# A change to a kernel

A Trainium2 kernel in raw Bass. Each change is traced through the code before it is run; then its result is given, and at the end why.

## The inputs

From the reference program:

~~~python
D_MODEL = 1024
BATCH = 1
SEQ = 512
DEPTH = 1
DEC_BATCH = 1
DEC_SEQ = 1024
PAST_LEN = 128
H_RET = 8
DK_RET = 64
DV_RET = 64
RET_CHUNK = 128
H_MLA = 4
MLA_Q_RANK = 256
MLA_KV_RANK = 128
MLA_NOPE = 128
MLA_ROPE = 64
MLA_V = 128
Q_BLOCK = 128
ROPE_BASE = 10000.0
D_MIX = H_RET * DV_RET + H_MLA * MLA_V
D_IN = 2 * H_RET * DK_RET + 2 * H_RET * DV_RET + MLA_Q_RANK + MLA_KV_RANK + MLA_ROPE
N_GROUPS = 4
EXPERTS_PER_GROUP = 8
N_EXPERTS = N_GROUPS * EXPERTS_PER_GROUP
TOP_K = 2
D_EXPERT = 512
MOE_BLOCK = 128
EPS = 1e-6
kernel_name = 'hymba_retnet_mla_hmoe_encoder'
_drawn_inputs = setup_inputs
def setup_inputs(seed: int = 0) -> dict:
    key = jax.random.key(seed)
    ks = jax.random.split(key, 20)
    f32 = jnp.float32
    nrm = lambda k, shape, scale: jax.random.normal(k, shape, f32) * scale
    base_decay = -(5.0 + jnp.arange(H_RET, dtype=f32)) * math.log(2.0)
    return {
        'x_prompt': nrm(ks[0], (BATCH, SEQ, D_MODEL), 1.0),
        'x_sample': nrm(ks[1], (DEC_BATCH, DEC_SEQ, D_MODEL), 1.0),
        'g_mix': 1.0 + nrm(ks[2], (DEPTH, D_MODEL), 0.01),
        'w_in': nrm(ks[3], (DEPTH, D_MODEL, D_IN), D_MODEL ** -0.5),
        'ret_log_decay': base_decay[None, None, :] + nrm(ks[4], (DEPTH, 2, H_RET), 0.1),
        'ret_gn_g': 1.0 + nrm(ks[5], (DEPTH, H_RET * DV_RET), 0.01),
        'mla_q_norm_g': 1.0 + nrm(ks[6], (DEPTH, MLA_Q_RANK), 0.01),
        'w_q_up': nrm(ks[7], (DEPTH, MLA_Q_RANK, H_MLA * (MLA_NOPE + MLA_ROPE)), MLA_Q_RANK ** -0.5),
        'mla_kv_norm_g': 1.0 + nrm(ks[8], (DEPTH, MLA_KV_RANK), 0.01),
        'w_kv_up': nrm(ks[9], (DEPTH, MLA_KV_RANK, H_MLA * (MLA_NOPE + MLA_V)), MLA_KV_RANK ** -0.5),
        'w_out': nrm(ks[10], (DEPTH, D_MIX, D_MODEL), D_MIX ** -0.5),
        'g_ffn': 1.0 + nrm(ks[11], (DEPTH, D_MODEL), 0.01),
        'w_router_group': nrm(ks[12], (DEPTH, D_MODEL, N_GROUPS), D_MODEL ** -0.5),
        'w_router_expert': nrm(ks[13], (DEPTH, D_MODEL, N_EXPERTS), D_MODEL ** -0.5),
        'w_exp_gate': nrm(ks[14], (DEPTH, N_EXPERTS, D_MODEL, D_EXPERT), D_MODEL ** -0.5),
        'w_exp_up': nrm(ks[15], (DEPTH, N_EXPERTS, D_MODEL, D_EXPERT), D_MODEL ** -0.5),
        'w_exp_down': nrm(ks[16], (DEPTH, N_EXPERTS, D_EXPERT, D_MODEL), D_EXPERT ** -0.5),
        'g_final': 1.0 + nrm(ks[17], (D_MODEL,), 0.01),
    }
def setup_inputs(seed=0):
    import zlib
    import numpy as np
    out = dict(_drawn_inputs(seed))
    spreads = {}
    factors = {'g_mix': 3.03,
     'ret_gn_g': 5.763,
     'mla_q_norm_g': 8.0,
     'mla_kv_norm_g': 7.256,
     'g_ffn': 3.097,
     'g_final': 5.744}
    for name, (base, spread) in spreads.items():
        noise = np.random.default_rng([zlib.crc32(name.encode()), seed]).standard_normal(out[name].shape)
        drawn = base * np.exp(spread * noise) if base else spread * noise
        out[name] = __import__('jax').numpy.asarray(drawn.astype(out[name].dtype))
    for name, factor in factors.items():
        out[name] = (out[name] * factor).astype(out[name].dtype)
    return out
~~~

## The kernel

This version passes the check below. Parts that the changes do not touch are left out, as marked.

~~~python
from contextlib import ExitStack
import numpy as np
import concourse.bass as bass
from concourse import mybir
F32 = mybir.dt.float32
F32R = mybir.dt.float32r
BF16 = mybir.dt.bfloat16
I32 = mybir.dt.int32
U32 = mybir.dt.uint32
ALU = mybir.AluOpType
ACT = mybir.ActivationFunctionType
AX = mybir.AxisListType
P = 128
D = 1024
KD = D // P
SEQS = ((0, 4), (4, 8))
TILES = 12
TOK = TILES * P
HR, DR = 8, 64
RW = HR * DR
HM, NOPE, ROPE, VD = 4, 128, 64, 128
QRANK, KVRANK = 256, 128
CW = QRANK + KVRANK + ROPE
# ... lines 24 to 26 left out
M_W = 1536
W_QN, W_KT, W_VT, W_QR, W_CAT = 0, 1024, 1536, 2048, 2560
class Steps:
    def __init__(self, eng, sem, per):
        self.eng, self.sem, self.per, self.base, self.n = eng, sem, per, 0, 0
# ... lines 32 to 44 left out
    for half in (0, 1):
        body(0, half, False)
    with eng.Fori(1, tiles // 2 - 1) as r:
        for half in (0, 1):
            body(r, half, False)
    for half in (0, 1):
        body(tiles // 2 - 1, half, half == 1)
def settle_waits(eng, tick):
    eng.sem_inc(tick, 1)
def three_passes(pe, out, st_hi, st_lo, mv_hi, mv_lo, first, last):
    pe.matmul(out, st_hi, mv_hi, start=first, stop=False)
    pe.matmul(out, st_hi, mv_lo, start=False, stop=False)
    return pe.matmul(out, st_lo, mv_hi, start=False, stop=last)
# ... lines 58 to 64 left out
def phase_sem(nc, sems, name):
    sems.append(nc.alloc_semaphore(name))
    return sems[-1]
def phase_project(nc, x_all, w_in, g_mix, g_q, g_kv, rope, ident_d, log_decay, gn_g, dist_d, index_d, span_d, mid, mixT, w_cat, absorb, shared):
    with ExitStack() as ctx:
        def sb(name, shape, dt=F32):
            return ctx.enter_context(nc.sbuf_tensor("a_" + name, shape, dt))
# ... lines 72 to 75 left out
        NST = 6
# ... lines 77 to 82 left out
        late = sb("late", [P, NST, 512])
# ... lines 84 to 95 left out
        ident = sb("ident", [P, P])
        g_col, eps = sb("g_col", [P, KD]), sb("eps", [P, 1])
        index, rate, wk = sb("index", [P, 4]), sb("rate", [P, 2, HR]), sb("wk", [P, 2, HR])
        rate2, dec = sb("rate2", [P, HR]), sb("dec", [P, HR])
        ssq, root, rstd = sb("ssq", [P, N]), sb("root", [P, N]), sb("rstd", [P, N])
# ... lines 101 to 106 left out
        gate = [late[:, i] for i in range(2)]
# ... lines 108 to 110 left out
        junk = early[:, 0:512].bitcast(BF16)
# ... lines 112 to 130 left out
        s_sq, s_root, s_rstd = sem("sq"), sem("root"), sem("rstd")
# ... lines 132 to 138 left out
        s_ps, s_sc, s_o, s_osq, s_var, s_ort, s_rs, s_nrm = (
            sem(n) for n in ("ps", "sc", "o", "osq", "var", "ort", "rs", "nrm"))
# ... lines 141 to 149 left out
        for first, tiles in SEQS:
# ... lines 151 to 572 left out
        def _(dve):
# ... lines 574 to 584 left out
            def invert(t):
                one = slice(t, t + 1)
# ... lines 587 to 597 left out
            def rotate(n, src):
# ... lines 599 to 601 left out
                one = rstd[:, t:t + 1]
# ... lines 603 to 632 left out
            def scan(t, part):
# ... lines 634 to 636 left out
                for i in due:
                    _, rows, a, b = scan_steps[i]
# ... lines 639 to 692 left out
            def latent(t):
# ... lines 694 to 697 left out
                one = rstd[:, t:t + 1]
# ... lines 699 to 714 left out
                both = c_tok[:, CW - DR:CW + DR].rearrange("p (a d) -> p a d", a=2)
# ... lines 716 to 795 left out
def out_piece(shared, table, k, c):
    first = table[k][c] * 512
    return shared[:, first:first + 512]
def phase_latent(nc, mid, w_cat, w_out, rope, ident_d, mixT, absorb, shared):
    SCALE = float(NOPE + ROPE) ** -0.5
    with ExitStack() as ctx:
        def sb(name, shape, dt=F32):
            return ctx.enter_context(nc.sbuf_tensor("c_" + name, shape, dt))
# ... lines 804 to 806 left out
        ident = sb("ident", [P, P])
        angles = sb("angles", [P, TILES, 2, DR])
        work, late = sb("work", [P, 4096]), sb("late", [P, 3, 512])
# ... lines 810 to 813 left out
        v_hi, v_lo = sb("v_hi", [P, TILES, P], F32R), sb("v_lo", [P, TILES, P], F32R)
# ... lines 815 to 817 left out
        pT3_hi, pT3_lo = sb("pT_hi", [P, 8, 512], F32R), sb("pT_lo", [P, 8, 512], F32R)
# ... lines 819 to 829 left out
        pt = ctx.enter_context(nc.psum_tensor("c_pt", [P, 1024], F32))
        po = ctx.enter_context(nc.psum_tensor("c_po", [P, 512], F32))
# ... lines 832 to 845 left out
        s_pt, s_phi, s_plo = sem("pt"), sem("phi"), sem("plo")
        s_o, s_oev, s_ost = sem("o"), sem("oev"), [sem("ost0"), sem("ost1")]
        groups = [(0, h, 0) for h in range(HM)] + [(1, h, b) for h in range(HM) for b in (1, 2)]
        NG_ = len(groups)
        units = [(s, h, b, j) for s, h, b in groups for j in range(4)]
        NU = len(units)
        halves = [SEQS[s][1] // 4 for s, _, _, _ in units]
        done = [sum(halves[:u]) for u in range(NU + 1)]
# ... lines 854 to 873 left out
        def _(sp):
# ... lines 875 to 878 left out
            def load_out(i):
# ... lines 880 to 884 left out
                first = RW + i * P if i < HM else (i - HM) * P
                sp.dma_start(o_raw[i % 2], w_out[first:first + P, :]).then_inc(s_oraw[i % 2], 16)
            def keep_out(g):
                _, h, b = groups[g]
# ... lines 889 to 923 left out
        def _(pool):
            for t in range(TILES):
                pool.wait_ge(s_chi, t + 1)
                cols = slice(t * P, (t + 1) * P)
# ... lines 928 to 935 left out
        def _(pe):
# ... lines 937 to 950 left out
            def queries(g):
                _, h, b = groups[g]
# ... lines 953 to 958 left out
                cols = slice(b * 512, (b + 1) * 512)
# ... lines 960 to 964 left out
            def rotary(n):
# ... lines 966 to 975 left out
                for j in range(2):
                    for k in range(2):
                        cols = slice((2 * n + j) * P, (2 * n + j + 1) * P)
# ... lines 979 to 999 left out
            def fold(h, c):
# ... lines 1001 to 1007 left out
                rows = slice(W_VT + h * P, W_VT + (h + 1) * P)
                cols = slice(c * 512, (c + 1) * 512)
                three_passes(pe, pz[:], w_hi[:, rows], w_lo[:, rows], w_hi[:, cols], w_lo[:, cols],
                             True, True).then_inc(s_f, 1)
            def scores(u):
                s, h, b, j = units[u]
                g = u // 4
                first, tiles = SEQS[s]
# ... lines 1016 to 1019 left out
                pe.wait_ge(s_clo, first + tiles)
# ... lines 1021 to 1030 left out
            def transposes(u, part):
                pe.wait_ge(s_pn, u + 1)
                for i, c in list(enumerate(banks(u)))[part]:
                    if bank_free(u, i):
                        pe.wait_ge(s_plo, bank_free(u, i))
                    else:
                        pe.wait_ge(s_aev, 4)
                    for k in range(4):
                        ins = pe.transpose(pt[:, c * 512 + k * P:c * 512 + (k + 1) * P],
                                           pn_sb[u % 2][:, (4 * i + k) * P:(4 * i + k + 1) * P], ident[:])
                    ins.then_inc(s_pt, 1)
            def weigh(g, part):
                s, h, b = groups[g]
                first, tiles = SEQS[s]
                pe.wait_ge(s_plo, done[4 * g + 4])
                if g:
                    pe.wait_ge(s_oev, g)
                else:
                    pe.wait_ge(s_turn, 1)
                pe.wait_ge(s_vlo, 1 if s == 0 else 3)
                for k in range(4 * part, 4 * part + 4):
# ... lines 1052 to 1057 stand in the diff
                elif u in (3, 5, 7, 9):
                    turn((u + 1) // 2)
                elif u in (4, 6):
# ... lines 1061 to 1096 left out
            for u in range(NU):
                if u + 2 < NU:
# ... lines 1099 to 1101 left out
                if u >= 4 and u % 4 == 0:
                    weigh(u // 4 - 1, 0)
                transposes(u, slice(0, 1))
                if u > 4 * HM and u % 4 == 0:
                    aside(u + 1)
# ... lines 1107 to 1114 stand in the diff
                act.wait_ge(s_ct[t % 3], 16 * (t // 3 + 1))
                cols = slice(t * P, (t + 1) * P)
                x3 = stage[t % 3].rearrange("p (k i) -> p k i", k=4)
                nc.scalar.copy(cq_hi[:, :, cols], x3[:, 0:2, :])
                nc.scalar.copy(key_hi[:, :, cols], x3[:, 2:4, :]).then_inc(s_chi, 1)
# ... lines 1120 to 1123 left out
            def take_values(b):
                act.wait_ge(s_v, 2 * b + 1)
                nc.scalar.copy(v_hi[:, 4 * b:4 * b + 4, :].rearrange("p t d -> p (t d)"),
# ... lines 1127 to 1149 left out
            def split_mix(k):
                act.wait_ge(s_oraw[k % 2], 16 * (k // 2 + 3))
                act.wait_ge(s_q, 11 if k == 0 else 12)
                if k >= 2:
                    act.wait_ge(s_f, 8)
                for c in range(2):
                    ins = nc.scalar.copy(out_piece(shared, OUT_HI, k, c), o_raw[k % 2][:, c * 512:(c + 1) * 512])
                ins.then_inc(s_ohi, 1)
# ... lines 1158 to 1162 left out
            def expo(u):
# ... lines 1164 to 1169 left out
                one = slice(u % 2, u % 2 + 1)
                nc.scalar.activation(p_sb[u % 2][:, 0:S], ps[u % 2][:, 0:S], ACT.Exp, bias=nmax[:, one],
                                     accum_out=total[:, one]).then_inc(s_exp, 1)
            def take_hi(u, part):
                g, j = u // 4, u % 4
                for i, c in list(enumerate(banks(u)))[part]:
                    act.wait_ge(s_pt, done[u] + i + 1)
                    if g:
                        act.wait_ge(s_o, weighed[g] - (1 if g > HM and i == 0 else 0))
# ... lines 1179 to 1181 left out
            def take_out(g):
                act.wait_ge(s_o, weighed[g + 1])
                if g >= 2:
                    act.wait_ge(s_ost[g % 2], 16 * (g // 2))
                nc.scalar.copy(oT[:, g % 2, :], po[:]).then_inc(s_oev, 1)
            def prepare(u):
# ... lines 1188 to 1206 left out
                elif u in (10, 11):
                    take_queries(u - 6)
                elif u in (12, 14):
# ... lines 1210 to 1217 stand in the diff
                elif u % 4 == 1 and 21 <= u <= 41:
                    take_fold((u - 17) // 8, (u - 17) // 4 % 2)
                elif u == 16:
# ... lines 1221 to 1247 left out
            for u in range(NU):
                if u + 1 < NU:
# ... lines 1250 to 1252 left out
                take_hi(u, slice(0, 1))
                if u > 4 * HM and u % 4 == 0:
                    aside(u + 1)
                if u >= 4 and u % 4 == 0:
# ... lines 1257 to 1262 stand in the diff
            def take_m(c):
                cols = slice(c * 512, (c + 1) * 512)
                dve.wait_ge(s_mhi, c + 1)
                nc.vector.scalar_tensor_tensor(out=m_lo[:, cols], in0=pt[:, cols], scalar=SCALE,
                                               in1=m_hi[:, cols].bitcast(F32), op0=ALU.mult,
                                               op1=ALU.subtract).then_inc(s_mlo, 1)
            def take_values(b):
                dve.wait_ge(s_v, 2 * b + 2)
                nc.vector.tensor_copy(v_lo[:, 4 * b:4 * b + 4, :].rearrange("p t d -> p (t d)"),
# ... lines 1272 to 1276 left out
            def rotate(n):
# ... lines 1278 to 1294 left out
                nc.vector.tensor_tensor(rot[:, n % 2, :, :, DR:2 * DR], part1, part2, ALU.add).then_inc(s_rot, 1)
# ... lines 1296 to 1303 left out
            def split_mix(k):
                dve.wait_ge(s_ohi, HM + k + 1)
                for c in range(2):
                    ins = nc.vector.tensor_tensor(out_piece(shared, OUT_LO, k, c), o_raw[k % 2][:, c * 512:(c + 1) * 512],
                                                  out_piece(shared, OUT_HI, k, c).bitcast(F32), ALU.subtract)
                ins.then_inc(s_olo, 1)
# ... lines 1310 to 1318 left out
            def normalize(u):
                S = SEQS[units[u][0]][1] * P
                one = slice(u % 2, u % 2 + 1)
                dve.wait_ge(s_exp, u + 1)
                nc.vector.reciprocal(share[:, one], total[:, one]).then_inc(s_share, 1)
                dve.wait_ge(s_share, u + 1)
                if u >= 2:
                    dve.wait_ge(s_pt, done[u - 1])
                nc.vector.tensor_scalar(pn_sb[u % 2][:, 0:S], p_sb[u % 2][:, 0:S], share[:, one], None,
                                        ALU.mult).then_inc(s_pn, 1)
            def take_lo(u):
                j = u % 4
                for i, c in enumerate(banks(u)):
                    dve.wait_ge(s_phi, done[u] + i + 1)
                    nc.vector.tensor_tensor(pT3_lo[:, 4 * i:4 * i + 4, j * P:(j + 1) * P],
                                            pt[:, c * 512:(c + 1) * 512].rearrange("p (k i) -> p k i", k=4),
                                            pT3_hi[:, 4 * i:4 * i + 4, j * P:(j + 1) * P].bitcast(F32),
                                            ALU.subtract).then_inc(s_plo, 1)
            def prepare(u):
# ... lines 1338 to 1357 left out
                elif u % 4 == 0 and 20 <= u <= 40:
                    take_queries(u // 4 + 1)
                if u % 4 == 0 and 16 <= u <= 44:
# ... lines 1361 to 1368 stand in the diff
                                    ALU.subtract).then_inc(s_wlo, 1)
            dve.wait_ge(s_whi, 2)
            nc.vector.tensor_tensor(w_lo[:, W_VT:W_QR], w_raw[:, 0:512], w_hi[:, W_VT:W_QR].bitcast(F32),
# ... lines 1372 to 1388 left out
            for u in range(NU):
                normalize(u)
                if u:
                    take_lo(u - 1)
                if u + 2 < NU:
# ... lines 1394 to 1404 stand in the diff
def raw_span(j):
    return slice(2048 * (j % 2), 2048 * (j % 2 + 1))
KB = 1024
SHARED_WORDS, SPLIT_WORDS, PLAIN_WORDS = 16384, 11264, 25536
class Map:
# ... lines 1410 to 1424 left out
    def add(self, shape, dt=F32):
# ... lines 1426 to 1431 left out
class Experts:
    def __init__(self, shared, split, plain, sem):
# ... lines 1434 to 1436 left out
        self.xT_hi, self.xT_lo = halves.add([P, D], F32R), halves.add([P, D], F32R)
        self.hT_hi, self.hT_lo = halves.add([P, FE], F32R), halves.add([P, FE], F32R)
        place = Map(plain, 84 * KB)
        self.raw = place.at([P, 3, 4096], F32, 0)
        self.y_sb = [place.at([P, D], F32, (48 + 4 * i) * KB) for i in range(2)]
        self.xg = [place.at([P, D], F32, (56 + 4 * i) * KB) for i in range(2)]
        self.act_g, self.h_sb = place.at([P, FE], F32, 80 * KB), place.at([P, FE], F32, 82 * KB)
        sb = place.add
# ... lines 1445 to 1451 stand in the diff
        self.spare = sb([P, 1], I32)
        self.blocks = sb([1, 2, NBLK], I32)
        self.n_pairs = sb([1, 2], I32)
# ... lines 1455 to 1458 left out
        self.s_gate, self.s_up, self.s_y = sem("gate"), sem("up"), sem("y")
# ... lines 1460 to 1462 left out
    def upper(self, eng, j, n, moved=False):
# ... lines 1464 to 1468 left out
        cols = raw_span(j)
        eng.copy(self.w_hi[j // 2][:, cols], self.source(j, moved)).then_inc(self.s_whi[j], 1)
    def lower(self, eng, j, n, moved=False):
        eng.wait_ge(self.s_whi[j], n + 1)
        cols = raw_span(j)
        eng.tensor_tensor(self.w_lo[j // 2][:, cols], self.source(j, moved),
                          self.w_hi[j // 2][:, cols].bitcast(F32), ALU.subtract).then_inc(self.s_wlo[j], 1)
def phase_mix(nc, block, sems, shared, split, plain, acc, ex, mixT, x_all, g_ffn, w_rg, w_re, ident_d, route_d, blocks_d, x_mid,
              h_rows, table, s_tick, s_tock, w_exp):
    with ExitStack() as ctx:
# ... lines 1479 to 1481 left out
        sb = place.add
# ... lines 1483 to 1490 left out
        ident, g_row = ex.ident, ex.g_row
        route = sb([P, 2 * NE + 2 * P])
        e_id, e_grp = route[:, 0:NE], route[:, NE:2 * NE]
        before, ones = route[:, 2 * NE:2 * NE + P], route[:, 2 * NE + P:]
        ex.ones = ones
        w_r, g_col = sb([P, KD, NG + NE]), sb([P, KD])
        eps = sb([P, 1])
        junk = sb([P, D], BF16)
        ssq, root, rstd = sb([P, 1]), sb([P, 1]), sb([P, 1])
# ... lines 1500 to 1510 left out
        odds, part = sb([P, NG + 1]), sb([P, NG + 1])
# ... lines 1512 to 1515 left out
        po = [acc[:, 1024 * i:1024 * (i + 1)] for i in range(2)]
# ... lines 1517 to 1520 left out
        s_mhi, s_mlo, s_po, s_x2, s_sq, s_root, s_rstd, s_h = (
            sem(n) for n in ("mhi", "mlo", "po", "x2", "sq", "root", "rstd", "h"))
        s_ht, s_htev, s_r, s_rev, s_hot, s_pp, s_spot = (sem(n) for n in ("ht", "htev", "r", "rev", "hot", "pp", "spot"))
# ... lines 1524 to 1528 left out
        def _(sp):
# ... lines 1530 to 1556 left out
        def _(pool):
            nc.gpsimd.memset(eps[:], EPS).then_inc(s_init, 1)
            spare = empty[:].rearrange("p (m n a) -> p m n a", n=P, a=2)
# ... lines 1560 to 1593 left out
        def _(pe):
            def project(t, half):
                pe.wait_ge(s_mlo, t + 1)
                pe.wait_ge(s_x2, t - 1 if not isinstance(t, int) else max(0, t - 1))
                for b in range(2):
                    for k in range(KD):
                        rows = slice(k * P, (k + 1) * P)
# ... lines 1601 to 1636 left out
        def _(act):
# ... lines 1638 to 1669 left out
        def _(dve):
# ... lines 1671 to 1709 left out
            def tile(r, half, last):
# ... lines 1711 to 1715 left out
                nc.vector.tensor_tensor(x2[:, half, :], po[half], xr[:, half, :], ALU.add).then_inc(s_x2, 1)
# ... lines 1717 to 1719 left out
                nc.vector.scalar_tensor_tensor(out=h_sb[:, half, :], in0=x2[:, half, :], scalar=rstd[:, 0:1],
                                               in1=g_row[:], op0=ALU.mult, op1=ALU.mult).then_inc(s_h, 1)
# ... lines 1722 to 1727 left out
                settle_waits(dve, s_tock)
                steps.chain(nc.vector.max(g8max[:], g8[:]))
                settle_waits(dve, s_tock)
# ... lines 1731 to 1738 left out
                settle_waits(dve, s_tock)
                steps.chain(nc.vector.max(e8[:], lem[:]))
                settle_waits(dve, s_tock)
# ... lines 1742 to 1746 left out
                nc.vector.tensor_tensor(hot[:, 2, :], hot[:, 0, :], hot[:, 1, :], ALU.add).then_inc(s_hot, 1)
# ... lines 1748 to 1756 left out
        def count_blocks(dve):
# ... lines 1758 to 1768 left out
            nc.vector.tensor_reduce(gone[:], uses[:], AX.X, ALU.add)
            tail.chain(nc.vector.tensor_scalar(who[:], who[:], float(NE - 1), None, ALU.min))
            tail.chain(nc.vector.tensor_tensor(base[:], step_no[:], gone[:], ALU.subtract))
            tail.chain(nc.vector.tensor_scalar(base[:], base[:], 1.0, float(P), ALU.add, ALU.mult))
            nc.vector.tensor_copy(blocks[:, 0, NE:], who[0:1, :])
            nc.vector.tensor_scalar(blocks[:, 1, NE:], base[0:1, :], float(ROWS - P), None, ALU.min)
            tail.chain(nc.vector.tensor_scalar(many_i[:, 0:1], incl[:, NE - 1:NE], float(NE + 1), None, ALU.add))
            tail.chain(nc.vector.tensor_scalar(many_i[:, 0:1], many_i[:, 0:1], 1, None, ALU.logical_shift_right))
            nc.vector.tensor_copy(n_pairs[:, 0:1], many_i[0:1, 0:1])
            nc.vector.tensor_scalar(n_pairs[:, 1:2], many_i[0:1, 0:1], float(-NE // 2), None, ALU.add).then_inc(ex.s_pairs, 1)
        return s_h, count_blocks
def phase_experts(nc, block, sems, split, plain, acc, ex, w_exp, h_rows, table, s_tick, x_mid, g_final, out, s_normed, count_blocks):
    KF = FE // P
    with ExitStack() as ctx:
# ... lines 1783 to 1795 stand in the diff
        s_raw, s_whi, s_wlo = ex.s_raw, ex.s_whi, ex.s_wlo
        s_xt, s_xhi, s_xlo = sem("xt"), sem("xhi"), sem("xlo")
        s_lists, s_copied, s_coded = sem("lists"), sem("copied"), sem("coded")
        s_late, s_xg, s_store = ([sem(f"{n}{i}") for i in range(2)] for n in ("late", "xg", "store"))
        s_gate, s_up, s_y = ex.s_gate, ex.s_up, ex.s_y
        s_silu, s_h, s_ht, s_hhi, s_hlo = (sem(n) for n in ("silu", "h", "ht", "hhi", "hlo"))
# ... lines 1802 to 1804 left out
        s_sq, s_root, s_rstd, s_out, s_kept = (sem(n) for n in ("sq", "root", "rstd", "out", "kept"))
        s_diag, s_across, s_both, s_twice, s_index = (sem(n) for n in ("diag", "across", "both", "twice", "index"))
        s_za, s_zb, s_late_out = sem("za"), sem("zb"), sem("late_out")
        py_end, p_twice, p_across = acc[:, 1024:2048], px, acc[:, 3584:3584 + P]
# ... lines 1809 to 1814 stand in the diff
        def each_block(eng, body):
            for half in range(2):
                body(0, half, False)
            eng.wait_ge(ex.s_pairs, 1)
# ... lines 1819 to 1826 left out
        def _(sp):
# ... lines 1828 to 1846 left out
            for j in (4, 5):
                sp.wait_ge(s_wlo[j - 4], 2 * last + 2)
                sp.dma_start(ex.source(j, True), w_exp[2][e_end][:, span(j)]).then_inc(ex.s_moved[j - 4], 16)
# ... lines 1850 to 1857 left out
            for j in (2, 3):
                sp.wait_ge(s_wlo[j], 2 * last + 2)
                fetch(j)
# ... lines 1861 to 1872 stand in the diff
        @block.gpsimd
        def _(pool):
            x_rows = x_mid.rearrange("t p n -> (t p) n")
            by_place = table.rearrange("(r x) a -> r (x a)", x=NE)
            def gather_rows(half, index):
                pool.indirect_dma_start(out=xg[half][:], out_offset=None, in_=h_rows,
                                        in_offset=bass.IndirectOffsetOnAxis(ap=index, axis=0),
                                        bounds_check=ROWS - 1, oob_is_err=False).then_inc(s_xg[half], 16)
            def add_rows(n, half, index):
                pool.wait_ge(s_ya, n + 1)
                pool.wait_ge(s_yd, n + 1)
                settle_waits(pool, s_tick)
                pool.indirect_dma_start(out=x_rows, out_offset=bass.IndirectOffsetOnAxis(ap=index, axis=0),
                                        in_=y_sb[half][:], in_offset=None, bounds_check=ROWS - 1,
                                        oob_is_err=False, compute_op=ALU.add).then_inc(s_store[half], 16)
            def list_late(half, n):
                row = pool.value_load(blocks[0:1, 1, bass.ds(n, 1)], min_val=0, max_val=ROWS - P)
                e = pool.value_load(blocks[0:1, 0, bass.ds(n, 1)], min_val=0, max_val=NE - 1)
                pool.dma_start(late[half][:], by_place[bass.ds(row, P), bass.ds(2 * e, 2)]).then_inc(s_late[half], 16)
            pool.dma_start(lists.rearrange("p e a -> p (e a)"), by_place[0:P, :]).then_inc(s_lists, 16)
            pool.wait_ge(s_lists, 16)
            settle_waits(pool, s_tick)
            for half in range(2):
                gather_rows(half, lists[:, half, 0:1])
            for n in range(NE - 4):
                half = n % 2
                if n >= 2:
                    pool.wait_ge(s_ya, n - 1)
# ... lines 1901 to 1907 stand in the diff
                if n >= 2:
                    pool.wait_ge(s_store[half], 16 * (n // 2))
                if n:
                    add_rows(n - 1, 1 - half, lists[:, n - 1, 0:1])
            nc.gpsimd.tensor_copy(code[1], lists[:, NE - 5, 0:1]).then_inc(s_coded, 1)
            pool.wait_ge(s_coded, 3)
            pool.wait_ge(ex.s_pairs, 1)
            def take_list(r, half):
                n = 2 * r + half
                pool.wait_ge(s_store[half], 16 * r)
# ... lines 1918 to 1941 stand in the diff
                pool.indirect_dma_start(out=xg[half][:], out_offset=None, in_=x_rows,
                                        in_offset=bass.IndirectOffsetOnAxis(ap=code[half], axis=0),
                                        bounds_check=ROWS - 1, oob_is_err=False).then_inc(s_xg[half], 16)
            pool.wait_ge(s_xg[0], 16 * (last + 2))
            pool.wait_ge(s_ya, 2 * last + 1)
            pool.wait_ge(s_yd, 2 * last + 1)
            nc.gpsimd.tensor_tensor(xg[0][:], xg[0][:], y_sb[0][:], ALU.add).then_inc(s_za, 1)
            out_rows = out.rearrange("t p n -> (t p) n")
            pool.wait_ge(s_kept, 16 * TILES)
            pool.wait_ge(s_index, 3)
            for half in range(2):
                pool.wait_ge(s_out, TILES + half + 1)
                settle_waits(pool, s_tick)
                pool.indirect_dma_start(out=out_rows, out_offset=bass.IndirectOffsetOnAxis(
                    ap=code[1] if half else ex.spare[:], axis=0), in_=xg[half][:], in_offset=None,
                    bounds_check=ROWS - 1, oob_is_err=False).then_inc(s_late_out, 16)
        @block.tensor
        def _(pe):
# ... lines 1960 to 1964 left out
            def take_in(m, acc, n):
                for k in range(KD):
                    if k % 4 == 0:
                        pe.wait_ge(s_wlo[2 * m + k // 4], n + 1)
                    rows, cols = slice(k * P, (k + 1) * P), slice(k * FE, (k + 1) * FE)
# ... lines 1970 to 1972 left out
            def give_out(n, ks, py=py, own=False):
# ... lines 1974 to 1978 left out
                for k in ks:
                    if k % 2 == 0:
                        pe.wait_ge(s_wlo[4 + k // 2], n + 1)
                    for b in range(2):
                        rows, cols = slice(k * P, (k + 1) * P), slice(k * D + b * 512, k * D + (b + 1) * 512)
# ... lines 1984 to 1986 left out
            def turn_hidden(n):
                pe.wait_ge(s_h, n + 1)
# ... lines 1989 to 1991 left out
                ins.then_inc(s_ht, 1)
            pe.wait_ge(s_xg[0], 16)
            transpose_rows(0, 0)
            transpose_rows(1, 0)
            def step(r, half, final):
                n = 2 * r + half
                pe.wait_ge(s_xlo, 2 * (n + 1))
                pe.wait_ge(s_h, n)
                take_in(0, pg, n).then_inc(s_gate, 1)
                take_in(1, pu, n).then_inc(s_up, 1)
                if not (final and half):
                    pe.wait_ge(s_xg[1 - half], 16 * (r + half + 1))
# ... lines 2004 to 2012 left out
            pe.wait_ge(s_diag, 1)
            pe.matmul(p_across, ex.ones, diag, start=True, stop=True).then_inc(s_across, 1)
            give_out(2 * last + 1, range(KF), py_end, True).then_inc(s_y, 1)
            pe.wait_ge(s_both, 1)
            pe.wait_ge(s_ya, 2 * last + 1)
            pe.wait_ge(s_yd, 2 * last + 1)
            for b in range(2):
                cols = slice(b * 512, (b + 1) * 512)
# ... lines 2021 to 2023 left out
        def _(act):
# ... lines 2025 to 2030 left out
            def take_y(n, r, half):
                act.wait_ge(s_y, n + 1)
                act.wait_ge(s_copied, n + 1)
                act.wait_ge(s_store[half], 16 * r)
                nc.scalar.activation(y_sb[half][:, 0:512], py[:, 0:512], ACT.Copy,
                                     scale=gate[half][:, 0:1]).then_inc(s_ya, 1)
            def late(n, first, moved=False):
                split(4, n, moved)
                split(5, n, moved)
                act.wait_ge(s_ht, n + 1)
                if not first:
                    act.wait_ge(s_y, n)
                nc.scalar.copy(hT_hi[:], ph[:]).then_inc(s_hhi, 1)
            def step(r, half, final):
                n = 2 * r + half
                again = not (isinstance(r, int) and n == 0)
# ... lines 2047 to 2052 stand in the diff
                    split(3, n)
                if isinstance(r, int):
# ... lines 2055 to 2077 stand in the diff
            square(TILES, xg[0][:])
            act.wait_ge(s_zb, 2)
            square(TILES + 1, xg[1][:])
        @block.vector
        def _(dve):
            def split(j, n, moved=False):
                ex.lower(nc.vector, j, n, moved)
            def rows_lo(n):
                for b in range(2):
                    cols = slice(b * 512, (b + 1) * 512)
                    dve.wait_ge(s_xhi, 2 * n + b + 1)
                    nc.vector.tensor_tensor(xT_lo[:, cols], px[:, cols], xT_hi[:, cols].bitcast(F32),
                                            ALU.subtract).then_inc(s_xlo, 1)
            def take_y(n, r, half):
                dve.wait_ge(s_y, n + 1)
                dve.wait_ge(s_copied, n + 1)
                dve.wait_ge(s_store[half], 16 * r)
                nc.vector.tensor_scalar(y_sb[half][:, 512:1024], py[:, 512:1024], gate[half][:, 0:1], None,
                                        ALU.mult).then_inc(s_yd, 1)
            nc.vector.memset(eps[:], EPS).then_inc(s_eps, 1)
            def hidden(n):
                dve.wait_ge(s_silu, n + 1)
                dve.wait_ge(s_up, n + 1)
                nc.vector.tensor_tensor(h_sb[:], act_g[:], pu[:], ALU.mult).then_inc(s_h, 1)
            def late(n, moved=False):
                dve.wait_ge(s_hhi, n + 1)
                nc.vector.tensor_tensor(hT_lo[:], ph[:], hT_hi[:].bitcast(F32), ALU.subtract).then_inc(s_hlo, 1)
                split(4, n, moved)
                split(5, n, moved)
            def step(r, half, final):
                n = 2 * r + half
                again = not (isinstance(r, int) and n == 0)
                if again:
# ... lines 2111 to 2116 stand in the diff
                    split(3, n)
                else:
                    count_blocks(dve)
                if isinstance(r, int):
# ... lines 2121 to 2145 stand in the diff
                dve.wait_ge(s_root, i + 1)
                nc.vector.reciprocal(rstd[:, one], root[:, one]).then_inc(s_rstd, 1)
                dve.wait_ge(s_rstd, i + 1)
# ... lines 2149 to 2154 stand in the diff
                    nc.vector.tensor_tensor(xg[1][:], xg[1][:], p_twice, ALU.add).then_inc(s_zb, 1)
                    dve.wait_ge(s_zb, 1)
                    dve.wait_ge(s_y, 2 * last + 2)
                    nc.vector.scalar_tensor_tensor(out=xg[1][:], in0=py_end, scalar=gate[1][:, 0:1], in1=xg[1][:],
                                                   op0=ALU.mult, op1=ALU.add).then_inc(s_zb, 1)
                scale(i, x_sum[t])
            for half in range(2):
                scale(TILES + half, xg[half][:])
def tables():
    inv = np.float32(1) / (10000.0 ** (np.arange(0, DR, 2) / DR)).astype(np.float32)
    pos = np.concatenate([np.arange(n * P, dtype=np.float32) for _, n in SEQS])
# ... lines 2166 to 2192 left out
def build(nc, d, out):
    def scratch(name, shape, dt=F32):
        return nc.dram_tensor("s_" + name, shape, dt, kind="Internal").ap()
    mid = scratch("mid", (TILES, P, M_W))
# ... lines 2197 to 2200 left out
    with ExitStack() as ctx:
        s_tick, s_tock = (ctx.enter_context(nc.semaphore(n)) for n in ("tick", "tock"))
        shared = ctx.enter_context(nc.sbuf_tensor("shared", [P, SHARED_WORDS], F32R))
# ... lines 2204 to 2209 left out
        split = ctx.enter_context(nc.sbuf_tensor("split", [P, SPLIT_WORDS], F32R))
        plain = ctx.enter_context(nc.sbuf_tensor("plain", [P, PLAIN_WORDS], F32))
        ex = Experts(shared, split, plain, lambda name: phase_sem(nc, sems, "e_" + name))
        acc = ctx.enter_context(nc.psum_tensor("acc", [P, 4096], F32))
        block = ctx.enter_context(nc.Block())
        s_normed, count_blocks = phase_mix(
            nc, block, sems, shared, split, plain, acc, ex, mixT, d["x"], d["g_ffn"], d["w_rg"], d["w_re"], d["ident"],
            d["route"], d["blocks"], x_mid, h_rows.rearrange("(t p) n -> t p n", p=P), table, s_tick, s_tock, w_exp)
        phase_experts(nc, block, sems, split, plain, acc, ex, w_exp, h_rows, table, s_tick, x_mid, d["g_final"], out,
# ... lines 2219 to 2234 left out
    cut = SEQS[0][1] * P
    return y[:, :cut], y[:, cut:]
~~~

## The check

Each version is built for the chip and then run in the instruction-level simulator with its race detector on. The run must end, and the outputs must be finite and agree with the reference within bounds. A version can fail by a data race, a semaphore race, a deadlock, NaN or inf, wrong values, a read of memory that it has not written, or a refusal by the build. The simulator fills memory that was never written with NaN and refuses most reads of bytes that still belong to an earlier tile.

## Change 1, to the kernel above

~~~diff
--- before.py
+++ after.py
@@ -1052,6 +1052,15 @@
                     ins = three_passes(pe, po[:], v_hi[:, first + k, :], v_lo[:, first + k, :],
                                        pT3_hi[:, k, :], pT3_lo[:, k, :], k == 0, k == tiles - 1)
                 ins.then_inc(s_o, 1)
+            def weigh_last(pair):
+                first, tiles = SEQS[groups[NG_ - 1][0]]
+                pe.wait_ge(s_plo, done[NU - 2 + 2 * pair])
+                pe.wait_ge(s_oev, NG_ - 1)
+                cols = slice(256 * pair, 256 * (pair + 1))
+                for k in range(tiles):
+                    ins = three_passes(pe, po[:, cols], v_hi[:, first + k, :], v_lo[:, first + k, :],
+                                       pT3_hi[:, k, cols], pT3_lo[:, k, cols], k == 0, k == tiles - 1)
+                ins.then_inc(s_o, 1)
             def prepare(u):
                 if u in (0, 1):
                     rotary(u + 2)
@@ -1107,8 +1116,9 @@
                     weigh(u // 4 - 1, 1)
                 transposes(u, slice(1, 2))
                 prepare(u)
-            for part in range(2):
-                weigh(NG_ - 1, part)
+                if u == NU - 2:
+                    weigh_last(0)
+            weigh_last(1)
         @block.scalar
         def _(act):
             def split_tile(t):
@@ -1210,8 +1220,8 @@
                     take_values(u // 2 - 5)
                 if u in (14, 22, 30, 38):
                     split_out(u // 8 - 1)
-                elif u in (39, 42, 45, 46):
-                    split_mix((39, 42, 45, 46).index(u))
+                elif u in (39, 42):
+                    split_mix((39, 42).index(u))
             def aside(u):
                 if u % 4 == 0 and 20 <= u <= 40:
                     take_queries(u // 4 + 1)
@@ -1257,6 +1267,8 @@
                     take_out(u // 4 - 1)
                 take_hi(u, slice(1, 2))
                 prepare(u)
+            split_mix(2)
+            split_mix(3)
             take_out(NG_ - 1)
         @block.vector
         def _(dve):
@@ -1361,8 +1373,8 @@
                     take_fold((u - 16) // 8, (u - 16) // 4 % 2)
                 if u in (14, 22, 30, 38):
                     split_out(u // 8 - 1)
-                elif u in (39, 42, 45, 46):
-                    split_mix((39, 42, 45, 46).index(u))
+                elif u in (39, 42):
+                    split_mix((39, 42).index(u))
             nc.vector.memset(key_lo[DR:P, 1, :].bitcast(F32), 0.0).then_inc(s_zero, 1)
             dve.wait_ge(s_whi, 1)
             nc.vector.tensor_tensor(w_lo[:, 0:W_VT], absorb[:], w_hi[:, 0:W_VT].bitcast(F32),
@@ -1394,11 +1406,14 @@
                     peak(u + 2)
                 prepare(u)
             take_lo(NU - 1)
+            split_mix(2)
+            split_mix(3)
 NE, NG, EPG = 32, 4, 8
 FE = 512
 ROWS = TILES * P
 MORE = 2 * ROWS // (P + 1)
 AHEAD = 5
+EARLY = 3
 NBLK = NE + MORE + AHEAD
 NEVER = 1.0e30
 NOWHERE = 1 << 20
@@ -1445,7 +1460,7 @@
         self.ident = sb([P, P])
         self.g_row, self.eps = sb([P, D]), sb([P, 1])
         self.lists = sb([P, NE, 2], I32)
-        self.late = [sb([P, 2], I32) for _ in range(2)]
+        self.late, self.mid = ([sb([P, 2], I32) for _ in range(2)] for _ in range(2))
         self.code = [sb([P, 1], I32) for _ in range(2)]
         self.gate = [sb([P, 1]) for _ in range(2)]
         self.ssq, self.root, self.rstd = (sb([P, TILES + 3]) for _ in range(3))
@@ -1783,13 +1798,12 @@
         def sem(name):
             return phase_sem(nc, sems, "e_" + name)
         ident, w_hi, w_lo, raw = ex.ident, ex.w_hi, ex.w_lo, ex.raw
-        lists, late, code, xg, y_sb, gate = ex.lists, ex.late, ex.code, ex.xg, ex.y_sb, ex.gate
+        lists, late, mid, code, xg, y_sb, gate = ex.lists, ex.late, ex.mid, ex.code, ex.xg, ex.y_sb, ex.gate
         xT_hi, xT_lo, act_g, h_sb = ex.xT_hi, ex.xT_lo, ex.act_g, ex.h_sb
         hT_hi, hT_lo, g_row, eps = ex.hT_hi, ex.hT_lo, ex.g_row, ex.eps
         ssq, root, rstd = ex.ssq, ex.root, ex.rstd
         blocks, n_pairs = ex.blocks, ex.n_pairs
         x_sum = [raw[:, t // 4, (t % 4) * D:(t % 4 + 1) * D] for t in range(TILES)]
-        junk = act_g[:].bitcast(BF16)
         py, px = acc[:, 0:1024], acc[:, 2048:3072]
         pg, pu, ph = acc[:, 1024:1536], acc[:, 1536:2048], acc[:, 3072:3584]
         s_const = sem("const")
@@ -1809,6 +1823,7 @@
         diag, both = h_sb[:, 0:P], h_sb[:, P:2 * P]
         id_a, id_b, hits = (h_sb[:, 2 * P + i:2 * P + i + 1] for i in range(3))
         order = list(range(4, TILES)) + list(range(4))
+        spare_row = y_sb[1][:, 0:512].bitcast(BF16)
         span = raw_span
         def last_pair(eng):
             return eng.value_load(n_pairs[0:1, 1:2], min_val=0, max_val=(MORE + 1) // 2) + (NE // 2 - 1)
@@ -1861,12 +1876,12 @@
             for j in (4, 5):
                 sp.wait_ge(s_wlo[j], 2 * last + 1)
                 fetch(j)
-            for i in range(3):
+            for i in range(EARLY):
                 keep(i)
             for j in (0, 1):
                 sp.wait_ge(s_wlo[4 + j], 2 * last + 2)
                 fetch(j)
-            for i in range(3, TILES):
+            for i in range(EARLY, TILES):
                 keep(i)
             sp.wait_ge(s_kept, 16 * TILES)
             sp.wait_ge(s_late_out, 32)
@@ -1901,7 +1916,9 @@
                     pool.wait_ge(s_yd, n - 1)
                 nc.gpsimd.tensor_copy(gate[half], lists[:, n, 1:2].bitcast(F32)).then_inc(s_copied, 1)
                 if n + 2 >= NE - 4:
-                    nc.gpsimd.tensor_copy(late[half], lists[:, n + 2, :]).then_inc(s_coded, 1)
+                    nc.gpsimd.tensor_copy(mid[half], lists[:, n + 2, :]).then_inc(s_coded, 1)
+                if n == NE - 8:
+                    pool.dma_start(late[0], by_place[0:P, 2 * NE - 4:2 * NE - 2]).then_inc(s_late[0], 16)
                 pool.wait_ge(s_xt, 2 * n + 2)
                 settle_waits(pool, s_tick)
                 gather_rows(half, lists[:, n + 2, 0:1])
@@ -1918,24 +1935,29 @@
                 pool.wait_ge(s_ya, n - 1)
                 pool.wait_ge(s_yd, n - 1)
                 settle_waits(pool, s_tick)
-                nc.gpsimd.tensor_copy(code[half], late[half][:, 0:1])
-                nc.gpsimd.tensor_copy(gate[half], late[half][:, 1:2].bitcast(F32)).then_inc(s_copied, 1)
+                nc.gpsimd.tensor_copy(code[half], mid[half][:, 0:1])
+                nc.gpsimd.tensor_copy(gate[half], mid[half][:, 1:2].bitcast(F32)).then_inc(s_copied, 1)
                 pool.wait_ge(s_copied, n + 1)
             last = last_pair(pool)
             with pool.Fori(NE // 2 - 2, last) as r:
                 for half in range(2):
                     n = 2 * r + half
-                    take_list(r, half)
-                    pool.wait_ge(s_xg[half], 16 * (r + 1))
-                    list_late(half, n + 2)
+                    pool.wait_ge(s_xg[1 - half], 16 * (r + half + 1))
+                    pool.wait_ge(s_coded, n - NE + 7)
+                    list_late(1 - half, n + 3)
                     pool.wait_ge(s_late[half], 16 * (r - NE // 2 + 3))
                     pool.wait_ge(s_xt, 2 * n + 2)
                     settle_waits(pool, s_tick)
                     gather_rows(half, late[half][:, 0:1])
+                    take_list(r, half)
+                    settle_waits(pool, s_tick)
+                    nc.gpsimd.tensor_copy(mid[half], late[half][:]).then_inc(s_coded, 1)
                     add_rows(n - 1, 1 - half, code[1 - half])
+            add_rows(2 * last - 1, 1, code[1])
+            pool.wait_ge(s_coded, 2 * last - NE + 7)
             take_list(last, 0)
-            add_rows(2 * last - 1, 1, code[1])
             take_list(last, 1)
+            pool.wait_ge(s_late[0], 16 * (last - NE // 2 + 3))
             pool.wait_ge(s_xt, 4 * last + 4)
             settle_waits(pool, s_tick)
             for half in range(2):
@@ -2047,6 +2069,8 @@
                 if again:
                     split(0, n)
                 rows_hi(n)
+                if final and half:
+                    take_y(n - 2, r - 1, half)
                 if again:
                     split(1, n)
                     split(2, n)
@@ -2055,23 +2079,24 @@
                     if n:
                         late(0, True)
                 else:
-                    take_y(n - 2, r - 1, half)
+                    if not (final and half):
+                        take_y(n - 2, r - 1, half)
                     late(n - 1, False)
                 act.wait_ge(s_gate, n + 1)
                 nc.scalar.activation(act_g[:], pg[:], ACT.Silu).then_inc(s_silu, 1)
             last = each_block(act, step)
             act.wait_ge(s_eps, 1)
             nc.scalar.activation(root[:, TILES + 2:], eps[:], ACT.Sqrt, bias=eps[:])
-            take_y(2 * last, last, 0)
-            late(2 * last + 1, False, True)
             def square(i, rows):
                 one = slice(i, i + 1)
-                nc.scalar.activation(junk, rows, ACT.Square, accum_out=ssq[:, one]).then_inc(s_sq, 1)
+                nc.scalar.activation(spare_row, rows, ACT.Square, accum_out=ssq[:, one]).then_inc(s_sq, 1)
                 act.wait_ge(s_sq, i + 1)
                 nc.scalar.activation(root[:, one], ssq[:, one], ACT.Sqrt, bias=eps[:],
                                      scale=1.0 / D).then_inc(s_root, 1)
-            act.wait_ge(s_h, 2 * last + 2)
             for i, t in enumerate(order):
+                if i == EARLY:
+                    take_y(2 * last, last, 0)
+                    late(2 * last + 1, False, True)
                 act.wait_ge(s_xmid[t // 2], 16)
                 square(i, x_sum[t])
             act.wait_ge(s_za, 1)
@@ -2111,6 +2136,8 @@
                     split(0, n)
                     hidden(n - 1)
                 rows_lo(n)
+                if final and half:
+                    take_y(n - 2, r - 1, half)
                 if again:
                     split(1, n)
                     split(2, n)
@@ -2121,25 +2148,11 @@
                     if n:
                         late(0)
                 else:
-                    take_y(n - 2, r - 1, half)
+                    if not (final and half):
+                        take_y(n - 2, r - 1, half)
                     late(n - 1)
             last = each_block(dve, step)
             hidden(2 * last + 1)
-            take_y(2 * last, last, 0)
-            dve.wait_ge(s_copied, 2 * last + 2)
-            dve.wait_ge(s_ht, 2 * last + 2)
-            nc.vector.tensor_copy(id_a, code[0])
-            nc.vector.tensor_copy(id_b, code[1]).then_inc(s_index, 1)
-            dve.wait_ge(s_index, 1)
-            nc.vector.tensor_scalar(diag, ident[:], id_b, None, ALU.mult).then_inc(s_diag, 1)
-            late(2 * last + 1, True)
-            dve.wait_ge(s_across, 1)
-            nc.vector.tensor_scalar(both, p_across, id_a, None, ALU.is_equal).then_inc(s_both, 1)
-            dve.wait_ge(s_both, 1)
-            nc.vector.tensor_reduce(hits, both, AX.X, ALU.add).then_inc(s_index, 1)
-            dve.wait_ge(s_index, 2)
-            nc.vector.scalar_tensor_tensor(out=ex.spare[:], in0=hits, scalar=float(NOWHERE), in1=id_a, op0=ALU.mult,
-                                           op1=ALU.add).then_inc(s_index, 1)
             dve.wait_ge(s_const, 16)
             def scale(i, rows):
                 one = slice(i, i + 1)
@@ -2149,6 +2162,22 @@
                 nc.vector.scalar_tensor_tensor(out=rows, in0=rows, scalar=rstd[:, one], in1=g_row[:],
                                                op0=ALU.mult, op1=ALU.mult).then_inc(s_out, 1)
             for i, t in enumerate(order):
+                if i == EARLY:
+                    take_y(2 * last, last, 0)
+                    dve.wait_ge(s_copied, 2 * last + 2)
+                    dve.wait_ge(s_ht, 2 * last + 2)
+                    nc.vector.tensor_copy(id_a, code[0])
+                    nc.vector.tensor_copy(id_b, code[1]).then_inc(s_index, 1)
+                    dve.wait_ge(s_index, 1)
+                    nc.vector.tensor_scalar(diag, ident[:], id_b, None, ALU.mult).then_inc(s_diag, 1)
+                    late(2 * last + 1, True)
+                    dve.wait_ge(s_across, 1)
+                    nc.vector.tensor_scalar(both, p_across, id_a, None, ALU.is_equal).then_inc(s_both, 1)
+                    dve.wait_ge(s_both, 1)
+                    nc.vector.tensor_reduce(hits, both, AX.X, ALU.add).then_inc(s_index, 1)
+                    dve.wait_ge(s_index, 2)
+                    nc.vector.scalar_tensor_tensor(out=ex.spare[:], in0=hits, scalar=float(NOWHERE), in1=id_a, op0=ALU.mult,
+                                                   op1=ALU.add).then_inc(s_index, 1)
                 if i == TILES - 2:
                     dve.wait_ge(s_twice, 1)
                     dve.wait_ge(s_xg[1], 16 * (last + 2))
~~~

### Trace

1. The hunks, in order.
- PE, latent phase: `weigh_last(pair)` replaces the last two `weigh` calls. It writes `po[:, cols]` in 256-column halves and touches `s_plo`, `s_oev`, `s_o`.
- ACT and DVE: `split_mix(2)` and `split_mix(3)` move from u = 45, 46 to after the loop.
- `EARLY = 3` and two `mid` tiles [P, 2] I32 are added.
- `junk` (on `act_g`) is replaced by `spare_row`, bytes 0..2047 of `y_sb[1]`.
- SP: the constant 3 becomes `EARLY`.
- POOL: copies go to `mid`, one plain DMA goes into `late[0]` on `s_late[0]`, and the loop and tail are reordered.
- ACT and DVE steps: `take_y` comes earlier in the final half.
- ACT tail: the `s_h` wait is dropped, and `take_y(2*last)` and `late` move to i == 3.
- DVE tail: the index block moves to i == 3.

2. `weigh_last` counts. NU = 48, `halves` is 1 for u < 16 and 2 after, so done[46] = 76 and done[48] = 80.
- Pair 0 waits `s_plo >= 76`. That is `take_lo` of units 44 and 45 (j = 0, 1), columns 0..255.
- Pair 1 waits `s_plo >= 80`, units 46 and 47.
- `s_o` still gains two increments for group 11, and `take_out(11)` waits `weighed[12]`, which is after both.
- `take_hi(46)` and `take_hi(47)` write columns 256..511 only, disjoint from what pair 0 reads.
- The `s_oev >= 11` wait orders the writes after `take_out(10)` at u = 44.

3. Two groups in the one `po` bank. Pair 0 runs k = 0..7 to its end before pair 1 is issued, and the Trainium skill, TensorE page, states that matmuls start and end in program order. The `start` of pair 1 clears the written bits but not the data, and nothing accumulates onto columns 0..255 afterwards. DVE's `take_lo(45)` sits in its trip u = 46 behind `normalize(46)` and needs nothing that PE issues after `weigh_last(0)`. No cycle forms here.

4. `split_mix(2)` and `split_mix(3)` keep their waits on `s_oraw`, `s_q`, `s_f` and `s_ohi`, and only move later. `load_out` is partly left out.

5. POOL list counts, NE = 32.
- The static loop copies `mid` at n = 26, 27, giving `s_coded` = 2, and `code[1]` makes it 3.
- At n = 24, `late[0]` receives columns 60:62, expert 30, and `s_late[0]` becomes 16.
- Trip r = 14, n = 28: waits `s_coded >= 3`, loads list 31 into `late[1]`, waits `s_late[0] >= 16`, gathers block 30, and copies `late[0]` to `mid[0]` (`s_coded` = 4).
- n = 29: waits `s_coded >= 4` and `s_xg[0] >= 256`, the count after the gather of block 30. It then loads list 32 into `late[0]` and waits `s_late[1] >= 16`.
- r = 15, n = 30: waits `s_late[0] >= 32`, which is met by that load.
- The last trip has r = last-1. `s_coded` ends at 3 + 2·last − 28 = 2·last − 25, which equals the tail's `2 * last - NE + 7`.
- `s_late[0]` ends at 16·(last − 13), matching the tail wait.
- The `mid` overwrite follows `pool.wait_ge(s_copied, n + 1)` in `take_list`.

6. The added tail line `add_rows(2 * last - 1, 1, code[1])`. The old loop also ends at n = 2·last − 1, with `add_rows(n - 1, ...)` storing block 2·last − 2, and the old tail stored block 2·last − 1 once. The new tail does the same, only earlier. `code[1]` was written by `take_list(last-1, 1)` and waited for. Writing L for last, this DMA reads all of `y_sb[1]` and raises `s_store[1]` from 16(L−1) to 16L.

7. Early `take_y` in the final half, n = 2L+1. The call is `take_y(2L-1, L-1, 1)`.
- It waits `s_y >= 2L`, `s_copied >= 2L` and `s_store[1] >= 16(L-1)`.
- POOL's copy for n = 2L−1 needs only `s_ya >= 2L-2`.
- The position of `give_out` in PE's step is left out (lines 2004 to 2012). The printed lines show no cycle.

8. Who else uses the bytes under `spare_row`? ACT's `take_y(2L-1, ...)` writes `y_sb[1][:, 0:512]`, and the DMA of step 6 reads them. `square` now writes `spare_row`, which is those same bytes viewed as [P, 1024] bf16. The shape and engine are legal. The question is whether the first `square` is ordered after the DMA's completion, `s_store[1] >= 16L`.
- ACT's own waits before `square(0)` include `s_store[1] >= 16(L-1)` in that `take_y`, which covers only the store of block 2L−3.
- The others are `s_gate >= 2L+2`, `s_eps` and `s_xmid[t // 2] >= 16`.
- `s_gate` comes from PE, whose printed waits in `step` and `take_in` are on `s_xlo`, `s_h`, `s_wlo` and `s_xg`. The gather of block 2L+1 is issued in the loop, before the tail store.
- So the only candidate is `s_xmid`, raised by SP's `fetch`, whose definition is left out.

9. What the printed lines imply about `fetch`. `x_sum` is loaded from `x_mid`, which `add_rows` accumulates into through `x_rows`. Blocks 2L and 2L+1 are never scattered into `x_mid`; they are patched through `xg` and `s_late_out`. Block 2L−1 is scattered, and those of its rows that are in neither of these two blocks have no other route into `out`. For the passing version to be correct and race-free, the `x_sum` loads must follow `s_store[1] >= 16L`. The Trainium skill, DMA page, states that only the completion semaphore orders a DMA reading what another wrote. The change also moves that store and its `take_y` earlier, which fits the loads waiting on it. With tokens scattered over all tiles this holds for every `s_xmid`, so `act.wait_ge(s_xmid[t // 2], 16)` places `square(0)` after the store. No later line reads `y_sb[1]`: block 2L+1 is read from `py_end`, and POOL adds `y_sb[0]` only. Successive squares are separated by `act.wait_ge(s_sq, i + 1)`. The dropped `s_h` wait guarded `act_g`, which `square` no longer writes.

10. Can the deferred tails deadlock? `order` starts 4, 5, 6, so i = 0..2 need `s_xmid[2]` and `s_xmid[3]`.
- The printed `fetch` calls: (2, 3) wait `s_wlo[j] >= 2L+2`, raised in step 2L+1. (4, 5) wait `s_wlo[j] >= 2L+1`, raised by `late(2L)` in the same step.
- SP runs both pairs before `keep(0)`, so tile 7 (i = 3, `s_xmid[3]`) is also loaded.
- `keep(0..2)` follow `scale(0..2)`. `fetch(0, 1)` wait `s_wlo[4 + j] >= 2L+2`, raised at i == 3 and needed only from i = 8.
- The moved split needs `s_moved`, which SP issues earlier.
- DVE at i == 3: `take_y(2L)` needs `s_copied >= 2L+1`. `take_list(last, 0)` gives it after `s_store[0] >= 16L` and `s_ya >= 2L-1`.
- `take_list(last, 1)` needs `s_store[1] >= 16L`, and that store is already issued.
- `late(2L+1, True)` needs `s_hhi` from ACT at i == 3, which waits `s_ht` and `s_y >= 2L+1`.
- PE's producers there lie partly in lines left out. If `give_out(2L)` waits only on `s_hlo`, `s_ya >= 2L` and `s_wlo`, all of these are already raised.

11. Remaining places. `gate[0]` is rewritten only by `take_list(last, 0)`, ahead of its reader. `diag`, `id_a` and `id_b` keep `s_ht >= 2L+2`. The early `late[0]` DMA reads `table` after `s_lists`. The space growth is 16 bytes plus padding.

12. Weighing. The counts agree in steps 2 and 5, the PSUM groups are sequential, and no printed cycle appears. The riskiest new access is `square` writing `spare_row` while the last store may be reading `y_sb[1]`. It is closed by `act.wait_ge(s_xmid[t // 2], 16)`, given the order that the `x_mid` loads require. That order rests on lines left out, so a data race is the leading remaining risk. A semaphore race on the added `s_coded` and `s_late` waits comes second. The forecast is a pass.

Verdict before the run: it passes the check (chance of passing: 62 in 100).

### Result

The version failed with a data race.

~~~text
RaceCondition: Single-core race (core 0)
READ(s_x_mid) without proper synchronization with prior op WRITE(s_x_mid) that updates e_store0 to 240, but this READ only waited on e_store0 >= 224 since its last clear or decrement (12 increments before that are not counted). Both are SDMA packets (numbered per (queue, engine) ring, over the whole run, in the order their producers registered them): prior is packet #149 on SWDGE queue 0 (qPoolDynamic) engine 1; current is packet #150 on SWDGE queue 0 (qPoolDynamic) engine 0: different SDMA engines of one queue, and nothing but a waited semaphore orders packets across engines. Remedy: wait the [cut]
Prior Instruction I-10459 :  PL DMACopy out=[dt.float32@s_x_mid_set:[[1024, 1536], [1, 1024]]] in=[dt.float32@plain_set+12288:[[25536, 128], [1, 1024]], dt.int32@plain_set+22760:[[25536, 128], [1, 1]], R[Pool_val_1535_10457]] queue=qPoolDynamic mode=Copy oob_is_err=False cce_op=AluOpType.add single_packet=False ant_dge_precooked=False  update:S[e_store0]+=16
Current Instruction I-10473 :  PL DMACopy out=[dt.float32@s_x_mid_set:[[1024, 1536], [1, 1024]]] in=[dt.float32@plain_set+13312:[[25536, 128], [1, 1024]], dt.int32@plain_set+22768:[[25536, 128], [1, 1]], R[Pool_val_1535_10471]] queue=qPoolDynamic mode=Copy oob_is_err=False cce_op=AluOpType.add single_packet=False ant_dge_precooked=False  update:S[e_store1]+=16
~~~

## Trying a fix

The message sets READ(s_x_mid) of the current DMA, which updates e_store1, against the prior WRITE that updates e_store0 to 240; the wait reached only 224. Its remedy is cut. Each add_rows does an accumulating read and write of x_mid. With 240 = 16·15, the prior is add_rows(28, 0, ...) and the current is add_rows(29, 1, ...), so last = 15. In the loop, take_list(r, half) waits for the store before the next one: take_list(14, 0) gave 224. Before the change, take_list(last, 0) stood ahead of the tail's add_rows and waited s_store[0] >= 240; moving add_rows(2 * last - 1, 1, code[1]) above it lost that wait. Step 6 missed this. A repair needs s_store[0] >= 16 * last before the DMA; a wait there keeps the early store. The loop's stores and the later x_mid gathers have their waits.

~~~diff
--- before.py
+++ after.py
@@ -1954,4 +1954,5 @@
                     nc.gpsimd.tensor_copy(mid[half], late[half][:]).then_inc(s_coded, 1)
                     add_rows(n - 1, 1 - half, code[1 - half])
+            pool.wait_ge(s_store[0], 16 * last)
             add_rows(2 * last - 1, 1, code[1])
             pool.wait_ge(s_coded, 2 * last - NE + 7)
~~~

The wait takes all 16 increments of the store of block 2·last-2, already issued in the loop, so the two accumulates cannot overlap and no cycle arises. The same count is awaited again in take_list(last, 0). No space is added. The main risk is a second fault hidden in the tail: the first square writes spare_row over y_sb[1] and likely relies on a store wait in SP's left-out fetch. A pass is more likely than not. Chance of passing: 77 in 100.

The patched version passed the check.

The run confirms that `pool.wait_ge(s_store[0], 16 * last)` cures the race, and the rest of the change passes with it; the patched version was not run on a chip. The store keeps its place ahead of `take_list(last, 0)`. What goes is only the overlap of the last two stores, which was the fault. The forecast's remark on SP's `fetch` is a guess at left-out lines. No other printed place needs the same wait.

## Why change 1 failed

The rule is in the message and in the Trainium skill, DMA page: a waited completion semaphore orders two DMAs, and an accumulate that overlaps another write to the same bytes can lose one. `add_rows` itself waits only on `s_ya` and `s_yd`. These lines were protected by the `s_store` wait inside `take_list`. On a chip the output could be wrong (not run): with `TOP_K = 2`, a token listed in both blocks can lose one expert's contribution.

The trace in hindsight. Step 6 went wrong: "The new tail does the same, only earlier." It checked the DMA's index `code[1]` and its source `y_sb[1]`, but not its destination `x_rows`, written with `compute_op=ALU.add`. The helper that the line crossed is printed with `pool.wait_ge(s_store[half], 16 * r)`. Step 10 even cites `s_store[0] >= 16L` there, but only for deadlock. Listing POOL's waits between the loop's last `add_rows` and the moved one would have shown none on `s_store[0]`; its last wait, in `take_list(last-1, 0)`, reached only 16(L−1).

Step 12 ranked `spare_row` as the riskiest access, and step 9 closed it by inference about the unprinted `fetch`. The patched version keeps that access and the simulator does not object. The counts in steps 2 and 5 recount correctly, but with last = 15 the trip r = 15 does not run here. Step 7 also overstated when it said that POOL's copy for n = 2L−1 needs only `s_ya >= 2L-2`: `take_list` waits on `s_yd` and `s_store[1]` too, and the change placed it behind the loop's `s_xg`, `s_coded`, `s_late` and `s_xt` waits. That slip did not cause this failure. Step 8's list of ACT's other waits before `square(0)` leaves out printed ones, on `s_y`, `s_copied` and `s_ht` among them; those three do not cover the last store either.

To carry over. When a DMA is moved above a helper call, list the waits inside that helper and check the DMA's destination as well as its source. With two DMAs that write one tensor and may touch the same rows, at least one of them accumulating, wait for the first one's completion count before the second is issued, also across a loop's exit.
